# A change to a kernel

A Trainium2 kernel in raw Bass. Each change is traced through the code before it is run; then its result is given, and at the end why.

## The inputs

From the reference program:

~~~python
D_MODEL = 1024
BATCH = 1
SEQ = 256
DEPTH = 1
CHUNK = 64
NORM_EPS = 1e-5
SB_HEADS = 8
SB_HEAD_DIM = 64
SB_WIDTH = SB_HEADS * SB_HEAD_DIM
Q_BLOCK = 128
POOL_WINDOWS = (2, 4, 8, 16)
POOL_GROUPS = len(POOL_WINDOWS)
POOL_GROUP_DIM = 128
POOL_WIDTH = POOL_GROUPS * POOL_GROUP_DIM
MIX_WIDTH = SB_WIDTH + POOL_WIDTH
IN_PROJ_WIDTH = 3 * SB_WIDTH + POOL_WIDTH
N_EXPERTS = 32
TOP_K = 4
D_FF = D_MODEL
SWIGLU_LIMIT = 7.0
SWIGLU_ALPHA = 1.702
EXPERT_BLOCK = 256
kernel_name = "stickbreak_pool_hybrid_moe"
_drawn_inputs = setup_inputs
def setup_inputs(seed: int = 0) -> dict:
    key = jax.random.key(seed)
    ks = jax.random.split(key, 17)
    f32 = jnp.float32
    nrm = lambda k, shape, s: jax.random.normal(k, shape, f32) * s
    L = DEPTH
    return {
        "x": jax.random.normal(ks[0], (BATCH, SEQ, D_MODEL), f32),
        "norm1_g": 1.0 + nrm(ks[1], (L, D_MODEL), 0.02),
        "w_in": nrm(ks[2], (L, D_MODEL, IN_PROJ_WIDTH), D_MODEL ** -0.5),
        "sb_norm_g": 1.0 + nrm(ks[3], (L, SB_WIDTH), 0.02),
        "w_pool": nrm(ks[4], (L, POOL_GROUPS, POOL_GROUP_DIM, POOL_GROUP_DIM), POOL_GROUP_DIM ** -0.5),
        "pool_scale": 1.0 + nrm(ks[5], (L, POOL_GROUPS, POOL_GROUP_DIM), 0.02),
        "w_out": nrm(ks[6], (L, MIX_WIDTH, D_MODEL), MIX_WIDTH ** -0.5),
        "norm2_g": 1.0 + nrm(ks[7], (L, D_MODEL), 0.02),
        "w_router": nrm(ks[8], (L, D_MODEL, N_EXPERTS), D_MODEL ** -0.5),
        "b_router": nrm(ks[9], (L, N_EXPERTS), 0.01),
        "w_gate_up": nrm(ks[10], (L, N_EXPERTS, D_MODEL, 2 * D_FF), D_MODEL ** -0.5),
        "b_gate_up": nrm(ks[11], (L, N_EXPERTS, 2 * D_FF), 0.02),
        "w_down": nrm(ks[12], (L, N_EXPERTS, D_FF, D_MODEL), D_FF ** -0.5),
        "b_down": nrm(ks[13], (L, N_EXPERTS, D_MODEL), 0.02),
        "final_norm_g": 1.0 + nrm(ks[14], (D_MODEL,), 0.02),
    }
def setup_inputs(seed=0):
    import zlib
    import numpy as np
    out = dict(_drawn_inputs(seed))
    spreads = {}
    factors = {'b_router': 2.869, 'b_gate_up': 6.653, 'b_down': 7.547, 'final_norm_g': 2.869}
    for name, (base, spread) in spreads.items():
        noise = np.random.default_rng([zlib.crc32(name.encode()), seed]).standard_normal(out[name].shape)
        drawn = base * np.exp(spread * noise) if base else spread * noise
        out[name] = __import__('jax').numpy.asarray(drawn.astype(out[name].dtype))
    for name, factor in factors.items():
        out[name] = (out[name] * factor).astype(out[name].dtype)
    return out
~~~

## The kernel

This version passes the check below. Parts that the changes do not touch are left out, as marked.

~~~python
from contextlib import ExitStack
import concourse.bass as bass
from concourse import mybir
F32 = mybir.dt.float32
I32 = mybir.dt.int32
BF16 = mybir.dt.bfloat16
ALU = mybir.AluOpType
ACT = mybir.ActivationFunctionType
AX_X = mybir.AxisListType.X
P = 128
EPS = 1e-5
TOP_K = 4
WINDOWS = (2, 4, 8, 16)
LIMIT = 7.0
ALPHA = 1.702
SLOTS = 64
SENTINEL = 2.0e38
TAKEN = 3.0e38
def build(nc, x, norm1_g, w_in, sb_norm_g, w_pool, pool_scale, w_out, norm2_g, w_router, b_router,
          w_gate_up, b_gate_up, w_down, b_down, final_norm_g, out):
    _, S, D = x.shape
    NIN = w_in.shape[2]
    _, NE, _, F2 = w_gate_up.shape
    F = F2 // 2
    SBW = sb_norm_g.shape[1]
    _, NG, GC, _ = w_pool.shape
    HD = 64
    TT = S // P
    KD = D // P
    KF = F // P
    NPAIR = SBW // P
    HALF = 512
    assert (S, D, F, NIN, NE, SBW, NG, GC) == (256, 1024, 1024, 2048, 32, 512, 4, 128)
    CHUNK = 2048
    RING = 16
    UP_CHUNKS = KD
    DOWN_CHUNKS = KF // 2
    PER_EXPERT = UP_CHUNKS + DOWN_CHUNKS
    BODY = 4
    NBODY = NE // BODY
    PER_BODY = BODY * PER_EXPERT
    EXTRA = 3
    PLACES = RING + EXTRA
    ORDER = [*range(12, 16), *range(0, 8), *range(RING, PLACES), *range(8, 12)]
    FIRST_PLACES = [ORDER[n % PLACES] for n in range(PER_BODY)]
    NEXT_SLOT = next(p for p in ORDER[PER_BODY % PLACES:] if p < RING)
    assert PER_BODY % RING == 0 and UP_CHUNKS == 8 and DOWN_CHUNKS == 4
    def slot_of(n, first=False):
        return FIRST_PLACES[n] if first else (NEXT_SLOT + n) % RING
# ... lines 50 to 58 left out
    with ExitStack() as ctx:
        def sb(name, shape, dt=F32):
            return ctx.enter_context(nc.sbuf_tensor(name, shape, dt))
        def sem(name):
            return ctx.enter_context(nc.semaphore(name))
# ... lines 64 to 69 left out
        xres = sb("xres", [P, TT, D])
        xn = sb("xn", [P, TT, D])
        area = sb("area", [P, 10240])
        def part(lo, n, a=None):
            v = area[:, lo:lo + n]
            return v if a is None else v.rearrange("p (a b) -> p a b", a=a)
        hT = part(0, KD * S, KD)
        mixT = [xn[:, 1, S * j:S * (j + 1)] for j in range(4)] + [part(S * j, S) for j in range(4)]
        qkT = part(2048, 2048, 8)
        vtok = part(4096, TT * SBW, TT)
        uT = part(5120, NG * (S + 16), NG)
        lw = [part(6208 + 768 * i, 768, 2) for i in range(2)]
        aw = [part(7744 + 768 * i, 768, 2) for i in range(2)]
        win = [part(9280 + 272 * i, 272) for i in range(2)]
        sq = part(9824, S)
        h2T = part(0, KD * S, KD)
        xT = [part(1024 * i, 1024, KD) for i in range(2)]
        extra = [part(2048 * (i + 1), CHUNK) for i in range(EXTRA)]
# ... lines 88 to 95 stand in the diff
        brow = sb("brow", [P, NE])
        bias = sb("bias", [P, HALF])
        row_of, sel = sb("row_of", [P, P]), sb("sel", [P, P])
        vecs = sb("vecs", [16, P])
        vecT = sb("vecT", [P, 24])
        ident = sb("ident", [P, P])
        masks = sb("masks", [P, 4 * P])
        negtri, negones, before, headmean = [masks[:, P * i:P * (i + 1)] for i in range(4)]
        pick = [masks[:, 2 * P * i:2 * P * (i + 1)].rearrange("p (a b) -> p a b", a=TT)
# ... lines 105 to 108 left out
        scat = [sb("scat0", [P, S])[:], wrouter[:].rearrange("p k e -> p (k e)")]
        iota = sb("iota", [P, S])
# ... lines 111 to 119 left out
        gate_fg = sb("gate_fg", [NE + 4, S])
        gateT, fg = gate_fg[0:NE, :], gate_fg[NE:NE + 4, :]
        rank = sb("rank", [P, TT, NE + 2])
        gtab = sb("gtab", [P, TT, NE // 2 + 1, 3])
        info = sb("info", [P, 3])
        stat = sb("stat", [P, 16])
# ... lines 126 to 132 stand in the diff
            lo = (k // 2) * 2 * P
            return src[:, lo + k % 2:lo + 2 * P:2]
        BG, BU, BY, BM = bank[4], bank[5], bank[6], bank[7]
        x_in = [sem(f"x_in{i}") for i in range(TT)]
        vecs_in = [sem(f"vecs_in{i}") for i in range(4)]
        wpool_in, wrouter_in, brow_in, bdown_in, fg_in = map(
            sem, ("wpool_in", "wrouter_in", "brow_in", "bdown_in", "fg_in"))
        wqk_in = [sem(f"wqk_in{i}") for i in range(8)]
        wv_in = [sem(f"wv_in{i}") for i in range(2)]
        wu_in = [sem(f"wu_in{i}") for i in range(2)]
        wout_in = [sem(f"wout_in{i}") for i in range(4)]
        chunk_in = [sem(f"chunk_in{i}") for i in range(PLACES)]
        bias_in = sem("bias_in")
        chunks_used = sem("chunks_used")
        gain_ok = sem("gain_ok")
        row_c, sel_ok = sem("row_c"), sem("sel_ok")
        out_done = sem("out_done")
        consts, ones_c, pool_c, iota_f, edge_c = map(sem, ("consts", "ones_c", "pool_c", "iota_f", "edge_c"))
        vec_t, vec_c = sem("vec_t"), sem("vec_c")
        warm = sem("warm")
        ssq, rtd, rinv, xn_ok = map(sem, ("ssq", "rtd", "rinv", "xn_ok"))
        tr, tr_c, tr_a, wrouter_c = map(sem, ("tr", "tr_c", "tr_a", "wrouter_c"))
        qk_ok, v_ok, u_ok, wo_half = map(sem, ("qk_ok", "v_ok", "u_ok", "wo_half"))
        q_c, k_c, v_c, v2_c, u_c = map(sem, ("q_c", "k_c", "v_c", "v2_c", "u_c"))
        win_add, win_out, mix_ok = map(sem, ("win_add", "win_out", "mix_ok"))
        z_ok, t1, t2, t3, l_add, l_ok, zc_ok, a_exp, a_ok, o_ok, o_c, sq_ok, ms_ok = map(
            sem, ("z_ok", "t1", "t2", "t3", "l_add", "l_ok", "zc_ok", "a_exp", "a_ok", "o_ok", "o_c",
                  "sq_ok", "ms_ok"))
        hs_rt, hs_inv, sbn = map(sem, ("hs_rt", "hs_inv", "sbn"))
        pool_ok, poolT_ok = sem("pool_ok"), sem("poolT_ok")
        wo_ok, x2_ok = sem("wo_ok"), sem("x2_ok")
        lg_ok, lg_c, mx, ntop, t8, mr, mask_ok, ex_ok, exm_ok, den, gate_ok = map(
            sem, ("lg_ok", "lg_c", "mx", "ntop", "t8", "mr", "mask_ok", "ex_ok", "exm_ok", "den",
                  "gate_ok"))
        maskb_ok, rank_ok, rank_c, cnt_m, flag_ok, gtab_ok, gT_ok, gT_c, bd_ok = map(
            sem, ("maskb_ok", "rank_ok", "rank_c", "cnt_m", "flag_ok", "gtab_ok", "gT_ok", "gT_c",
                  "bd_ok"))
        pick_ok, info_ok, info_c, scat_ok, ga_ok, gb_ok, xa_ok, xb_ok = map(
            sem, ("pick_ok", "info_ok", "info_c", "scat_ok", "ga_ok", "gb_ok", "xa_ok", "xb_ok"))
# ... lines 172 to 182 stand in the diff
            return ring[:, slot * CHUNK:(slot + 1) * CHUNK]
        def up_w(slot, gu, half):
            lo = gu * F + half * HALF
            return place(slot)[:, lo:lo + HALF]
        def down_w(slot, s, half):
            lo = s * D + half * HALF
            return place(slot)[:, lo:lo + HALF]
        def head_rms(j):
            return xn[:, 0, S * j:S * (j + 1)]
        block = ctx.enter_context(nc.Block())
        @block.sync
        def _(sp):
            for tt in range(TT):
                sp.dma_start(xres[:, tt, :], x[0, tt * P:(tt + 1) * P, :]).then_inc(x_in[tt], 16)
            for k in range(KD):
                sp.dma_start(w_qk[:, k, :], w_in[0, k * P:(k + 1) * P, 0:2 * SBW]).then_inc(
                    wqk_in[k], 16)
            for w, col, done in ((w_v, 2 * SBW, wv_in), (w_u, 3 * SBW, wu_in)):
                for c in range(2):
                    sp.dma_start(w[:, 4 * c:4 * c + 4, :],
                                 w_in[0, c * HALF:(c + 1) * HALF, col:col + SBW].rearrange(
                                     "(k p) n -> p k n", p=P)).then_inc(done[c], 16)
# ... lines 205 to 209 left out
            def rows_of(e, c, n):
                if c < UP_CHUNKS:
                    src = rows["wgu"][bass.ds(e * D + (c // 2) * 2 * P, 2 * P), :]
                    return src.rearrange("(p s) f -> p s f", s=2)[:, c % 2:c % 2 + n, :]
                c -= UP_CHUNKS
                src = rows["wd"][bass.ds(e * F + (c // 2) * 4 * P, 4 * P), :]
                return src.rearrange("(p s) f -> p s f", s=4)[:, 2 * (c % 2):2 * (c % 2) + 2 * n, :]
            def first_expert(e):
                for c in range(PER_EXPERT):
                    n = e * PER_EXPERT + c
                    s = slot_of(n, True)
                    if n < PLACES:
                        if 0 <= s < 4:
                            sp.wait_ge(qk_ok, 1)
                        elif 4 <= s < 6:
                            sp.wait_ge(v_ok, 1)
                        elif 6 <= s < 8:
                            sp.wait_ge(u_ok, 2)
                        elif s == RING:
                            sp.wait_ge(z_ok, NPAIR)
                        elif s > RING:
                            sp.wait_ge(o_ok, NPAIR)
                            sp.wait_ge(pool_ok, 2)
                        elif 8 <= s < 10:
                            sp.wait_ge(wo_half, 1)
                        elif 10 <= s < 12:
                            sp.wait_ge(wo_ok, 3)
                    else:
                        sp.wait_ge(chunks_used, n - (PLACES - 1))
                    src = rows_of(e, c, 1)
                    dst = place(s).rearrange("p (s f) -> p s f", s=src.shape[1])
                    sp.dma_start(dst, src).then_inc(chunk_in[s], 16)
            def load_expert(e, m0):
                for c in range(0, PER_EXPERT, 2):
                    s = slot_of(m0 + c)
                    sp.wait_ge(chunks_used, e * PER_EXPERT + (c + 1) - (RING - 1))
# ... lines 246 to 262 stand in the diff
            g.memset(ident[:], 0.0).then_inc(pool_c, 1)
            g.memset(negtri[:], -1.0).then_inc(pool_c, 1)
            g.memset(before[:], 1.0).then_inc(pool_c, 1)
            pool.wait_ge(pool_c, 3)
            g.affine_select(ident[:], ident[:], compare_op=ALU.not_equal, fill=1.0, base=0,
                            pattern=[[-1, P]], channel_multiplier=1).then_inc(consts, 1)
# ... lines 269 to 285 left out
            for gr in range(NG):
                pool.wait_ge(u_c, gr // 2 + 1)
                src = uT[:, gr, :]
                for lev in range(gr + 1):
# ... lines 290 to 294 left out
                    dst = win[lev % 2]
# ... lines 296 to 298 left out
                    src = dst
        @block.scalar
        def _(act):
# ... lines 302 to 309 left out
            for tt in range(TT):
                act.wait_ge(x_in[tt], 16)
                a.activation(xn[:, tt, :], xres[:, tt, :], ACT.Square,
                             accum_out=stat[:, tt:tt + 1]).then_inc(ssq, 1)
# ... lines 314 to 317 left out
            for tt in range(TT):
                act.wait_ge(tr, 2 * tt + 2)
                for k in range(4):
                    a.activation(hT[:, 4 + k, tt * P:(tt + 1) * P],
                                 bank[5 + 2 * tt][:, k * P:(k + 1) * P], ACT.Copy,
                                 scale=G1[:, 4 + k:5 + k]).then_inc(tr_a, 1)
# ... lines 324 to 333 left out
            for b in range(2):
                a.activation(qkT[:, 2 * b:2 * b + 2, :],
                             bank[b][:].rearrange("p (a t) -> p a t", a=2), ACT.Copy,
                             scale=float(HD) ** -0.5).then_inc(q_c, 1)
# ... lines 338 to 390 left out
            for tt in range(TT):
                act.wait_ge(x2_ok, 2 * tt + 2)
                a.activation(xn[:, tt, :], xres[:, tt, :], ACT.Square,
                             accum_out=stat[:, 4 + tt:5 + tt]).then_inc(ssq, 1)
                act.wait_ge(ssq, tt + 3)
                a.activation(stat[:, 6 + tt:7 + tt], stat[:, 4 + tt:5 + tt], ACT.Sqrt,
                             scale=1.0 / D, bias=epsc[:]).then_inc(rtd, 1)
            act.wait_ge(tr, 8)
            a.activation(h2T[:, 4:8, P:2 * P], bank[7][:].rearrange("p (k t) -> p k t", k=4),
                         ACT.Copy).then_inc(tr_a, 1)
            for tt in range(TT):
                act.wait_ge(ntop, tt + 1)
                a.activation(ex[:, tt, :], lg[:, tt, 0:NE], ACT.Exp,
# ... lines 404 to 414 stand in the diff
            with act.If(crowded):
                with act.Fori(0, NE) as e:
# ... lines 417 to 449 stand in the diff
            v.memset(ones[:], 1.0).then_inc(ones_c, 1)
            v.memset(headmean[:], 0.0).then_inc(edge_c, 1)
            dve.wait_ge(edge_c, 1)
            for h in range(2):
                v.memset(headmean[h * HD:(h + 1) * HD, h * HD:(h + 1) * HD],
                         1.0 / HD).then_inc(consts, 1)
            v.memset(negones[:], -1.0).then_inc(edge_c, 1)
            v.memset(epsc[:], EPS).then_inc(edge_c, 1)
            v.memset(rank[:], -1.0).then_inc(edge_c, 1)
# ... lines 459 to 466 left out
            for g in range(NG):
                v.tensor_scalar(edge[:, g, :], edge[:, g, :], float(WINDOWS[g]), None,
                                ALU.mult).then_inc(edge_c, 1)
            v.memset(gtab[:, :, :, 0:2], 0.0).then_inc(edge_c, 1)
            def choose_bias(e):
                return v.tensor_scalar(sel[:], row_of[:], iota[:, bass.ds(e, 1)], None,
                                       ALU.is_equal).then_inc(sel_ok, 1)
# ... lines 474 to 657 left out
            v.tensor_copy(gateT, bank[3][0:NE, 0:S]).then_inc(gT_c, 1)
            dve.wait_ge(flag_ok, 1)
            crowded = dve.value_load(flag[0:1, 0:1], min_val=0, max_val=1)
            def swiglu(n, ready, gbank, ubank, gc, uc, sg, tm, hh, before_up=None):
                dve.wait_ge(ready[0], ready[1])
                v.tensor_scalar(gatec, gbank[:], LIMIT, None, ALU.min).then_inc(gc, 1)
                if before_up is not None:
                    dve.wait_ge(before_up[0], before_up[1])
                v.tensor_scalar(upc, ubank[:], LIMIT, -LIMIT, ALU.min, ALU.max).then_inc(uc, 1)
                dve.wait_ge(gc, n)
                dve.wait_ge(uc, n)
                v.scalar_tensor_tensor(out=upc, in0=upc, scalar=1.0, in1=gatec, op0=ALU.add,
                                       op1=ALU.mult).then_inc(tm, 1)
                dve.wait_ge(tm, n)
                dve.wait_ge(sg, n)
                v.tensor_tensor(upc, upc, sig, ALU.mult).then_inc(hh, 1)
            def rows_out(e, r):
# ... lines 675 to 680 stand in the diff
                choose_bias(2 * q + 1)
                scatter_matrix(q + 1, 1 - p)
                rows_out(2 * q, 0)
                swiglu(2 * q + 2, (chunks_used, q * (2 * PER_EXPERT) + (PER_EXPERT + UP_CHUNKS)), BG, BU, gc_ok, uc_ok, sig_ok, t_ok, h_ok)
                choose_bias(2 * q + 2)
                gathered(q + 1, 1 - p, 0, ga_ok, xa_ok)
                gathered(q + 1, 1 - p, 1, gb_ok, xb_ok)
                rows_out(2 * q + 1, 1)
            with dve.If(crowded):
# ... lines 690 to 693 left out
                for tt in range(TT):
                    for hf in range(2):
                        v.tensor_copy(xn[:, tt, hf * HALF:(hf + 1) * HALF],
                                      bank[2 * tt + hf][:]).then_inc(n_acc, 1)
                with dve.Fori(0, NE) as e:
# ... lines 699 to 706 stand in the diff
                            dve.wait_ge(n_y, e + 1)
                        else:
                            dve.wait_ge(chunks_used, (e + 1) * PER_EXPERT)
                        dve.wait_ge(n_acc, e * 4 + (2 * tt + 4))
                        for hf in range(2):
                            v.scalar_tensor_tensor(
                                out=xn[:, tt, hf * HALF:(hf + 1) * HALF], in0=bank[5 + hf][:],
                                scalar=gate[:, tt, bass.ds(e, 1)],
                                in1=xn[:, tt, hf * HALF:(hf + 1) * HALF], op0=ALU.mult,
# ... lines 716 to 761 stand in the diff
            def mm(o, l, r, start=False, stop=False):
                return t.matmul(o, l, r, start=start, stop=stop, skip_group_check=True)
            def keep_warm(n):
                for _ in range(n):
                    mm(bank[3][:], ones[:], ones[:].unsqueeze(1).to_broadcast([P, 4, P]), start=True)
# ... lines 767 to 936 left out
            def add_bias(b, lo):
                mm(b[:], sel[lo:lo + 64, :], bias[lo:lo + 64, :], start=True)
# ... lines 939 to 952 left out
            def gather(q, p, kh, free, done, dst=BM, used=0):
                if free is not None:
                    pe.wait_ge(free, q + 1)
                for k in range(4):
                    for tt in range(TT):
# ... lines 958 to 960 left out
                        if used and k == 0 and tt == 0:
                            m.then_inc(chunks_used, used)
                m.then_inc(done, 1)
            add_bias(BU, 64)
            keep_warm(1)
            pe.wait_ge(pick_ok, 1)
# ... lines 967 to 969 left out
            for tt in range(TT):
                m = t.transpose(bank[3][0:NE, tt * P:(tt + 1) * P], gate[:, tt, :], ident[:])
            m.then_inc(gT_ok, 1)
            def add_b_down():
                pe.wait_ge(bdown_in, 16)
                pe.wait_ge(gT_c, 1)
                for tt in range(TT):
                    for hf in range(2):
# ... lines 978 to 986 stand in the diff
                    pe.wait_ge(chunk_in[slot & ~1], i * between + (16 * loads_of(m, False) - between))
                return slot
            def combine(q, p):
                pe.wait_ge(scat_ok, q + 1)
                pe.wait_ge(y_lo, 2 * q + 2)
                pe.wait_ge(y_hi, 2 * q + 2)
                for tt in range(TT):
                    for hf in range(2):
                        m = mm(bank[2 * tt + hf][:], scat[p][:, tt * P:(tt + 1) * P],
# ... lines 996 to 1003 stand in the diff
                               up_w(slot, gu, hf), stop=(k == KD - 1))
                return m
            pe.wait_ge(xa_ok, 1)
            for k in range(EARLY):
# ... lines 1008 to 1022 stand in the diff
                    gather(0, 0, 1, None, gb_ok, BY, EARLY)
                    pe.wait_ge(gtab_ok, 2)
                    slot_info(0, 0)
                    pe.wait_ge(xb_ok, 1)
                for k in range(EARLY if first else 0, KD):
                    up_step(i, m0 + k, body0, k, p, cols).then_inc(chunks_used, 1)
                if r % 2 == 0:
                    if not_first:
                        combine(q - 1, 1 - p)
                    else:
# ... lines 1033 to 1077 stand in the diff
                    for tt in range(TT):
                        for b in range(4):
                            lo = 64 * (b // 2)
                            col = SLOTS * (b % 2)
                            mm(bank[b][:], sel[lo:lo + 64, col:col + 1].to_broadcast([64, P]),
                               bias[lo:lo + 64, :], start=True)
# ... lines 1084 to 1109 stand in the diff
                        if tt == 0:
                            m.then_inc(n_y, 1)
                        else:
# ... lines 1113 to 1135 stand in the diff
    import numpy as _np
    import concourse.bacc as _bacc
    from concourse import mybir as _mybir
    from concourse.bass_utils import run_bass_kernel_spmd as _run
    nc = _bacc.Bacc("TRN2", target_bir_lowering=False, num_devices=1)
    arrays, args = {}, []
    for name in _INS:
        a = _np.ascontiguousarray(inputs[name])
        arrays[f"in_{name}_dram"] = a
        args.append(nc.dram_tensor(f"in_{name}_dram", a.shape, _mybir.dt.from_np(a.dtype),
                                   kind="ExternalInput").ap())
    shape = tuple(inputs["x"].shape)
# ... lines 1148 to 1151 left out
~~~

## The check

Each version is built for the chip and then run in the instruction-level simulator with its race detector on. The run must end, and the outputs must be finite and agree with the reference within bounds. A version can fail by a data race, a semaphore race, a deadlock, NaN or inf, wrong values, a read of memory that it has not written, or a refusal by the build. The simulator fills memory that was never written with NaN and refuses most reads of bytes that still belong to an earlier tile.

## Change 1, to the kernel above

~~~diff
--- before.py
+++ after.py
@@ -88,8 +88,12 @@
         gatec, upc, sig = [part(8192 + HALF * i, HALF) for i in range(3)]
         hidT = part(9728, HALF, 4)
         g2rows = part(7744, 2 * P)[0:4, :]
+        fgrow = part(2048, D)
         wide = sb("wide", [P, D])
         ypair = wide[:]
+        def ylast(r, half):
+            c = HALF * (r ^ half)
+            return wide[half * SLOTS:(half + 1) * SLOTS, c:c + HALF]
         hidT_all = wide[:].rearrange("p (a b) -> p a b", a=KF)
         wpool = sb("wpool", [P, NG, GC])
         wrouter = sb("wrouter", [P, KD, NE])
@@ -126,7 +130,9 @@
         epsc = sb("epsc", [P, 1])
         most = sb("most", [1, 2])
         flag = sb("flag", [1, 1], I32)
-        bank = [ctx.enter_context(nc.psum_tensor(f"bank{i}", [P, HALF], F32)) for i in range(8)]
+        acc = ctx.enter_context(nc.psum_tensor("acc", [P, TT, D], F32))
+        bank = [acc[:, b // 2, (b % 2) * HALF:(b % 2 + 1) * HALF] for b in range(4)]
+        bank += [ctx.enter_context(nc.psum_tensor(f"bank{i}", [P, HALF], F32)) for i in range(4, 8)]
         G1, SBG, PSC = vecT[:, 0:8], vecT[:, 8:12], vecT[:, 12:16]
         G2 = vecT[:, 16:24]
         def d_step(src, k):
@@ -172,11 +178,10 @@
         gc_ok, uc_ok, sig_ok, t_ok, h_ok, hT_ok, hT_c, y_lo, y_hi, comb_ok = map(
             sem, ("gc_ok", "uc_ok", "sig_ok", "t_ok", "h_ok", "hT_ok", "hT_c",
                   "y_lo", "y_hi", "comb_ok"))
-        n_up, n_gc, n_uc, n_sig, n_t, n_h, n_hT, n_hTc, n_y, n_acc = map(
-            sem, ("n_up", "n_gc", "n_uc", "n_sig", "n_t", "n_h", "n_hT", "n_hTc", "n_y",
-                  "n_acc"))
-        last_ok, sum_ok, fsq, fadd, frt, finv, fin = map(
-            sem, ("last_ok", "sum_ok", "fsq", "fadd", "frt", "finv", "fin"))
+        n_up, n_y, n_acc = map(sem, ("n_up", "n_y", "n_acc"))
+        gain_c, comb30, y30, y31, sum_ok, fsq, frt, finv, fmul, fin, fin_a = map(
+            sem, ("gain_c", "comb30", "y30", "y31", "sum_ok", "fsq", "frt", "finv", "fmul", "fin",
+                  "fin_a"))
         def place(slot):
             if slot >= RING:
                 return extra[slot - RING]
@@ -246,17 +251,26 @@
                     src = rows_of(e, c, 2)
                     dst = ring[:, s * CHUNK:(s + 2) * CHUNK].rearrange("p (s f) -> p s f", s=src.shape[1])
                     sp.dma_start(dst, src).then_inc(chunk_in[s], 16)
+            def load_last(e, m0):
+                for c in range(PER_EXPERT):
+                    s = slot_of(m0 + c)
+                    sp.wait_ge(chunks_used, e * PER_EXPERT + c - (RING - 1))
+                    src = rows_of(e, c, 1)
+                    dst = place(s).rearrange("p (s f) -> p s f", s=src.shape[1])
+                    sp.dma_start(dst, src).then_inc(chunk_in[s], 16)
             for r in range(BODY):
                 first_expert(r)
-            with sp.Fori(1, NBODY) as i:
+            with sp.Fori(1, NBODY - 1) as i:
                 for r in range(BODY):
                     load_expert(i * BODY + r, r * PER_EXPERT)
-            for n in range(4):
-                tt, c = n // 2, (n % 2) * HALF
-                sp.wait_ge(fin, n + 1)
-                sp.dma_start(out[0, tt * P:(tt + 1) * P, c:c + HALF],
-                             xn[:, tt, c:c + HALF]).then_inc(out_done, 16)
-            sp.wait_ge(out_done, 64)
+            for r in range(BODY - 1):
+                load_expert(NE - BODY + r, r * PER_EXPERT)
+            load_last(NE - 1, (BODY - 1) * PER_EXPERT)
+            sp.wait_ge(fin, 1)
+            sp.dma_start(out[0, 0:P, :], xn[:, 0, :]).then_inc(out_done, 16)
+            sp.wait_ge(fin, 2)
+            sp.dma_start(out[0, P:2 * P, 0:HALF], xn[:, 1, 0:HALF]).then_inc(out_done, 16)
+            sp.wait_ge(out_done, 48)
         @block.gpsimd
         def _(pool):
             g = nc.gpsimd
@@ -404,11 +418,18 @@
                              bias=negtop[:, tt:tt + 1]).then_inc(ex_ok, 1)
             act.wait_ge(flag_ok, 1)
             crowded = act.value_load(flag[0:1, 0:1], min_val=0, max_val=1)
-            def fast_expert(e, r):
+            def last_gains():
+                for c in (1, 0):
+                    act.wait_ge(gain_ok, 2 - c)
+                    a.activation(fgrow[:, c * HALF:(c + 1) * HALF], (BU, BM)[c][:], ACT.Copy).then_inc(
+                        gain_c, 1)
+            def fast_hidden(e):
                 act.wait_ge(gc_ok, e + 1)
                 a.activation(sig, gatec, ACT.Sigmoid, scale=ALPHA).then_inc(sig_ok, 1)
                 act.wait_ge(hT_ok, e + 1)
                 a.activation(hidT, BG[:].rearrange("p (j t) -> p j t", j=4), ACT.Copy).then_inc(hT_c, 1)
+            def fast_expert(e, r):
+                fast_hidden(e)
                 act.wait_ge(chunks_used, (e + 1) * PER_EXPERT)
                 lo = (r % 2) * SLOTS
                 a.activation(ypair[lo:lo + SLOTS, 0:HALF], BY[0:SLOTS, :], ACT.Copy).then_inc(y_lo, 1)
@@ -417,33 +438,39 @@
                     for tt in range(TT):
                         for hf in range(2):
                             n = e * 4 + (2 * tt + hf + 1)
-                            act.wait_ge(n_gc, n)
-                            a.activation(sig, gatec, ACT.Sigmoid, scale=ALPHA).then_inc(n_sig, 1)
-                            act.wait_ge(n_hT, n)
+                            act.wait_ge(gc_ok, n)
+                            a.activation(sig, gatec, ACT.Sigmoid, scale=ALPHA).then_inc(sig_ok, 1)
+                            act.wait_ge(hT_ok, n)
                             a.activation(hidT_all[:, 4 * hf:4 * hf + 4, :],
                                          BG[:].rearrange("p (j t) -> p j t", j=4),
-                                         ACT.Copy).then_inc(n_hTc, 1)
+                                         ACT.Copy).then_inc(hT_c, 1)
+                last_gains()
+                a.activation(stat[:, 15:16], epsc[:], ACT.Sqrt).then_inc(warm, 1)
             with act.Else():
-                with act.Fori(0, NE // 2) as q:
+                with act.Fori(0, NE // 2 - 1) as q:
                     for r in range(2):
                         fast_expert(q * 2 + r, r)
-            a.activation(stat[:, 15:16], epsc[:], ACT.Sqrt).then_inc(warm, 1)
-            def squares(tt, hf):
-                n = 2 * tt + hf
-                act.wait_ge(sum_ok, n + 1)
-                a.activation(xn[:, tt, hf * HALF:(hf + 1) * HALF],
-                             xres[:, tt, hf * HALF:(hf + 1) * HALF], ACT.Square,
-                             accum_out=stat[:, n:n + 1]).then_inc(fsq, 1)
-            def final_root(tt):
-                act.wait_ge(fadd, tt + 1)
+                fast_hidden(NE - 2)
+                act.wait_ge(chunks_used, (NE - 1) * PER_EXPERT)
+                a.activation(ylast(0, 0), BY[0:SLOTS, :], ACT.Copy).then_inc(y30, 1)
+                last_gains()
+                fast_hidden(NE - 1)
+                a.activation(stat[:, 15:16], epsc[:], ACT.Sqrt).then_inc(warm, 1)
+                act.wait_ge(chunks_used, NE * PER_EXPERT)
+                a.activation(ylast(1, 0), BY[0:SLOTS, :], ACT.Copy).then_inc(y31, 1)
+            for tt in range(TT):
+                act.wait_ge(sum_ok, tt + 1)
+                a.activation(xn[:, tt, :], acc[:, tt, :], ACT.Square,
+                             accum_out=stat[:, 8 + tt:9 + tt]).then_inc(fsq, 1)
+                act.wait_ge(fsq, tt + 1)
                 a.activation(stat[:, 10 + tt:11 + tt], stat[:, 8 + tt:9 + tt], ACT.Sqrt,
                              scale=1.0 / D, bias=epsc[:]).then_inc(frt, 1)
-            squares(0, 0)
-            squares(0, 1)
-            squares(1, 0)
-            final_root(0)
-            squares(1, 1)
-            final_root(1)
+            act.wait_ge(finv, 2)
+            act.wait_ge(fmul, 2)
+            a.activation(xn[:, 1, HALF:D], xres[:, 1, HALF:D], ACT.Copy,
+                         scale=stat[:, 11:12]).then_inc(fin_a, 1)
+            act.wait_ge(fin_a, 1)
+            act.dma_start(out[0, P:2 * P, HALF:D], xn[:, 1, HALF:D]).then_inc(out_done, 16)
         @block.vector
         def _(dve):
             v = nc.vector
@@ -675,6 +702,23 @@
                 dve.wait_ge(chunks_used, (e + 1) * PER_EXPERT)
                 lo = (r % 2) * SLOTS
                 v.tensor_copy(ypair[lo:lo + SLOTS, HALF:D], BY[SLOTS:P, :]).then_inc(y_hi, 1)
+            def clamped(n):
+                swiglu(n, (chunks_used, (n - 1) * PER_EXPERT + UP_CHUNKS), BG, BU, gc_ok, uc_ok, sig_ok,
+                       t_ok, h_ok)
+            def pick_twice(e, p):
+                for tt in range(TT):
+                    for r in range(2):
+                        d = v.tensor_scalar(pick[p][:, tt, r * SLOTS:(r + 1) * SLOTS],
+                                            iota[:, 1:SLOTS + 1], rank[:, tt, e:e + 1], None,
+                                            ALU.is_equal)
+                d.then_inc(pick_ok, 1)
+            def scatter_one(r, p):
+                n = NE // 2 + 1 + r
+                dve.wait_ge(info_ok, n)
+                v.tensor_copy(info[:], BM[:, 0:3]).then_inc(info_c, 1)
+                dve.wait_ge(info_c, n)
+                v.tensor_scalar(scat[p], iota[:], info[:, 2:3], info[:, r:r + 1], ALU.is_equal,
+                                ALU.mult).then_inc(scat_ok, 1)
             def fast_pair(q, p):
                 pick_rows(q + 1, 1 - p)
                 swiglu(2 * q + 1, (chunks_used, q * (2 * PER_EXPERT) + UP_CHUNKS), BG, BU, gc_ok, uc_ok, sig_ok, t_ok, h_ok)
@@ -699,8 +743,8 @@
                     for tt in range(TT):
                         for hf in range(2):
                             swiglu(e * 4 + (2 * tt + hf + 1), (n_up, e * 2 + (tt + 1)), bank[hf],
-                                   bank[2 + hf], n_gc, n_uc, n_sig, n_t, n_h,
-                                   (n_sig, e * 4 + (2 * tt + hf + 1)))
+                                   bank[2 + hf], gc_ok, uc_ok, sig_ok, t_ok, h_ok,
+                                   (sig_ok, e * 4 + (2 * tt + hf + 1)))
                         if tt == TT - 1:
                             choose_bias(e + 1)
                         if tt == 0:
@@ -716,46 +760,45 @@
                                 op1=ALU.add).then_inc(n_acc, 1)
                 dve.wait_ge(n_acc, 4 * NE + 4)
                 for tt in range(TT):
-                    for hf in range(2):
-                        v.tensor_tensor(xres[:, tt, hf * HALF:(hf + 1) * HALF],
-                                        xres[:, tt, hf * HALF:(hf + 1) * HALF],
-                                        xn[:, tt, hf * HALF:(hf + 1) * HALF],
-                                        ALU.add).then_inc(sum_ok, 1)
+                    v.tensor_tensor(acc[:, tt, :], xres[:, tt, :], xn[:, tt, :],
+                                    ALU.add).then_inc(sum_ok, 1)
             with dve.Else():
                 gathered(0, 0, 1, gb_ok, xb_ok, BY)
                 scatter_matrix(0, 0)
-                with dve.Fori(0, NE // BODY) as i:
+                with dve.Fori(0, NBODY - 1) as i:
                     for p in range(2):
                         fast_pair(i * 2 + p, p)
-                for tt in range(TT):
-                    for hf in range(2):
-                        dve.wait_ge(last_ok, 2 * tt + hf + 1)
-                        v.tensor_tensor(xres[:, tt, hf * HALF:(hf + 1) * HALF],
-                                        xres[:, tt, hf * HALF:(hf + 1) * HALF],
-                                        bank[2 * tt + hf][:], ALU.add).then_inc(sum_ok, 1)
-            def sum_squares(tt):
-                dve.wait_ge(fsq, 2 * tt + 2)
-                v.tensor_tensor(stat[:, 8 + tt:9 + tt], stat[:, 2 * tt:2 * tt + 1],
-                                stat[:, 2 * tt + 1:2 * tt + 2], ALU.add).then_inc(fadd, 1)
+                fast_pair(NE // 2 - 2, 0)
+                pick_twice(NE - 2, 0)
+                pick_twice(NE - 1, 1)
+                clamped(NE - 1)
+                choose_bias(NE - 1)
+                scatter_one(0, 1)
+                dve.wait_ge(comb_ok, NE // 2 - 1)
+                dve.wait_ge(scat_ok, NE // 2 + 1)
+                scatter_one(1, 0)
+                dve.wait_ge(chunks_used, (NE - 1) * PER_EXPERT)
+                v.tensor_copy(ylast(0, 1), BY[SLOTS:P, :]).then_inc(y30, 1)
+                clamped(NE)
+                dve.wait_ge(chunks_used, NE * PER_EXPERT)
+                v.tensor_copy(ylast(1, 1), BY[SLOTS:P, :]).then_inc(y31, 1)
+            def gained_last(tt):
+                dve.wait_ge(sum_ok, tt + 1)
+                v.tensor_tensor(xres[:, tt, :], acc[:, tt, :], fgrow, ALU.mult).then_inc(fmul, 1)
             def final_inverse(tt):
                 dve.wait_ge(frt, tt + 1)
                 v.reciprocal(stat[:, 10 + tt:11 + tt], stat[:, 10 + tt:11 + tt]).then_inc(finv, 1)
                 dve.wait_ge(finv, tt + 1)
-            def rows_final(tt, hf):
-                v.scalar_tensor_tensor(out=xn[:, tt, hf * HALF:(hf + 1) * HALF],
-                                       in0=xres[:, tt, hf * HALF:(hf + 1) * HALF],
-                                       scalar=stat[:, 10 + tt:11 + tt],
-                                       in1=(BG, BM)[hf][:], op0=ALU.mult,
-                                       op1=ALU.mult).then_inc(fin, 1)
-            dve.wait_ge(gain_ok, 1)
-            sum_squares(0)
+            dve.wait_ge(gain_c, 2)
+            gained_last(0)
             final_inverse(0)
-            rows_final(0, 0)
-            sum_squares(1)
-            rows_final(0, 1)
+            dve.wait_ge(fmul, 1)
+            v.tensor_scalar(xn[:, 0, :], xres[:, 0, :], stat[:, 10:11], None, ALU.mult).then_inc(fin, 1)
+            gained_last(1)
             final_inverse(1)
-            rows_final(1, 0)
-            rows_final(1, 1)
+            dve.wait_ge(fmul, 2)
+            v.tensor_scalar(xn[:, 1, 0:HALF], xres[:, 1, 0:HALF], stat[:, 11:12], None,
+                            ALU.mult).then_inc(fin, 1)
         @block.tensor
         def _(pe):
             t = nc.tensor
@@ -978,9 +1021,11 @@
                         m = mm(bank[2 * tt + hf][:], gateT[:, tt * P:(tt + 1) * P],
                                wide[0:NE, hf * HALF:(hf + 1) * HALF], start=True)
                 m.then_inc(bd_ok, 1)
-            def chunk_wait(i, m, first):
+            def chunk_wait(i, m, first, last=False):
                 slot = slot_of(m, first)
-                if first:
+                if last and slot % 2:
+                    pe.wait_ge(chunk_in[slot], 16 * (FIRST_PLACES.count(slot) + 1))
+                elif first:
                     pe.wait_ge(chunk_in[slot], 16 * loads_of(m, True))
                 else:
                     between = 16 * (PER_BODY // RING)
@@ -996,8 +1041,8 @@
                                ypair[:, hf * HALF:(hf + 1) * HALF])
                 m.then_inc(comb_ok, 1)
             EARLY = 4
-            def up_step(i, n, body0, k, p, cols):
-                slot = chunk_wait(i, n, body0)
+            def up_step(i, n, body0, k, p, cols, last=False):
+                slot = chunk_wait(i, n, body0, last)
                 for gu, b in ((0, BG), (1, BU)):
                     for hf in range(2):
                         m = mm(b[hf * SLOTS:(hf + 1) * SLOTS, :], xT[p][:, k, cols],
@@ -1008,15 +1053,35 @@
                 up_step(0, k, True, k, 0, slice(0, SLOTS))
             pe.wait_ge(flag_ok, 1)
             crowded = pe.value_load(flag[0:1, 0:1], min_val=0, max_val=1)
+            def add_bias_of(e):
+                pe.wait_ge(sel_ok, e + 1)
+                add_bias(BG, 0)
+                add_bias(BU, 64)
+            def turn_hidden(e):
+                pe.wait_ge(h_ok, e + 1)
+                for j in range(4):
+                    m = t.transpose(BG[:, j * P:(j + 1) * P], upc[:, j::4], ident[:])
+                m.then_inc(hT_ok, 1)
+            def down(i, e, m0, body0, last=False):
+                pe.wait_ge(hT_c, e + 1)
+                for c in range(DOWN_CHUNKS):
+                    n = m0 + UP_CHUNKS + c
+                    slot = chunk_wait(i, n, body0, last)
+                    for s in range(2):
+                        f = 2 * c + s
+                        half, j = f // 4, f % 4
+                        for hf in range(2):
+                            m = mm(BY[hf * SLOTS:(hf + 1) * SLOTS, :],
+                                   hidT[:, j, half * SLOTS:(half + 1) * SLOTS], down_w(slot, s, hf),
+                                   start=(f == 0), stop=(f == KF - 1))
+                    m.then_inc(chunks_used, 1)
             def fast_expert(i, r, q, p, body0, not_first):
                 e = 2 * q + r % 2
                 m0 = r * PER_EXPERT
                 cols = slice((r % 2) * SLOTS, (r % 2 + 1) * SLOTS)
                 first = not not_first and r == 0
                 if not first:
-                    pe.wait_ge(sel_ok, e + 1)
-                    add_bias(BG, 0)
-                    add_bias(BU, 64)
+                    add_bias_of(e)
                     if r % 2 == 0:
                         pe.wait_ge(xb_ok, q + 1)
                 else:
@@ -1033,45 +1098,85 @@
                         add_b_down()
                 else:
                     gather(q + 1, 1 - p, 0, info_c, ga_ok)
-                pe.wait_ge(h_ok, e + 1)
-                for j in range(4):
-                    m = t.transpose(BG[:, j * P:(j + 1) * P], upc[:, j::4], ident[:])
-                m.then_inc(hT_ok, 1)
+                turn_hidden(e)
                 if r % 2 == 0:
                     pe.wait_ge(pick_ok, q + 2)
                     slot_info(q + 1, 1 - p)
                 else:
                     gather(q + 1, 1 - p, 1, xa_ok, gb_ok)
-                pe.wait_ge(hT_c, e + 1)
-                for c in range(DOWN_CHUNKS):
-                    n = m0 + UP_CHUNKS + c
-                    slot = chunk_wait(i, n, body0)
-                    for s in range(2):
-                        f = 2 * c + s
-                        half, j = f // 4, f % 4
-                        for hf in range(2):
-                            m = mm(BY[hf * SLOTS:(hf + 1) * SLOTS, :],
-                                   hidT[:, j, half * SLOTS:(half + 1) * SLOTS], down_w(slot, s, hf),
-                                   start=(f == 0), stop=(f == KF - 1))
-                    m.then_inc(chunks_used, 1)
-            def final_gain():
-                pe.wait_ge(fg_in, 16)
-                for r in range(4):
-                    m = mm((BG, BM)[r // 2][:, (r % 2) * S:(r % 2 + 1) * S],
+                down(i, e, m0, body0)
+            def final_gain(c):
+                for r in (2 * c, 2 * c + 1):
+                    m = mm((BU, BM)[c][:, (r % 2) * S:(r % 2 + 1) * S],
                            ident[NE:NE + 4, NE + r:NE + r + 1].to_broadcast([4, P]), fg,
                            start=(r % 2 == 0), stop=(r % 2 == 1))
                 m.then_inc(gain_ok, 1)
-            def fast_body(i, first):
-                for r in range(BODY):
+            def fast_body(i, first, experts=BODY):
+                for r in range(experts):
                     q = i * 2 + r // 2
                     fast_expert(i, r, q, r // 2, first, not (first and r < 2))
+            def info_one(r, p):
+                n = NE // 2 + 1 + r
+                pe.wait_ge(pick_ok, n)
+                pe.wait_ge(info_c, n - 1)
+                for tt in range(TT):
+                    m = mm(BM[:, 0:3], pick[p][:, tt, :], gtab[:, tt, NE // 2 - 1, :],
+                           start=(tt == 0), stop=(tt == 1))
+                m.then_inc(info_ok, 1)
+            def combine_one(r, p, done):
+                pe.wait_ge(scat_ok, NE // 2 + 1 + r)
+                pe.wait_ge((y30, y31)[r], 2)
+                for tt in range(TT):
+                    for hf in range(2):
+                        m = mm(bank[2 * tt + hf], scat[p][hf * SLOTS:(hf + 1) * SLOTS,
+                                                          tt * P:(tt + 1) * P],
+                               ylast(r, hf), stop=(r == 1))
+                    if r == 1:
+                        m.then_inc(done, 1)
+                if r == 0:
+                    m.then_inc(done, 1)
+            def add_tokens():
+                for tt in range(TT):
+                    for hf in range(2):
+                        mm(bank[2 * tt + hf], ident[:], xres[:, tt, hf * HALF:(hf + 1) * HALF])
+            def last_pair():
+                i, q = NBODY - 1, NE // 2 - 1
+                e = NE - 2
+                add_bias_of(e)
+                pe.wait_ge(xb_ok, q + 1)
+                m0 = 2 * PER_EXPERT
+                for k in range(KD):
+                    up_step(i, m0 + k, False, k, 1, slice(0, SLOTS)).then_inc(chunks_used, 1)
+                combine(q - 1, 0)
+                turn_hidden(e)
+                info_one(0, 0)
+                down(i, e, m0, False)
+                e = NE - 1
+                add_bias_of(e)
+                m0 = 3 * PER_EXPERT
+                info_one(1, 1)
+                for k in range(KD):
+                    up_step(i, m0 + k, False, k, 1, slice(SLOTS, P), True).then_inc(chunks_used, 1)
+                    if k == 1:
+                        add_tokens()
+                    if k == 3:
+                        pe.wait_ge(info_c, NE // 2 + 2)
+                        pe.wait_ge(fg_in, 16)
+                        final_gain(1)
+                combine_one(0, 1, comb30)
+                pe.wait_ge(uc_ok, NE)
+                final_gain(0)
+                turn_hidden(e)
+                down(i, e, m0, False, True)
+                pe.wait_ge(comb30, 1)
+                combine_one(1, 0, sum_ok)
             with pe.If(crowded):
                 add_b_down()
                 for tt in range(TT):
                     turn(xn, tt)
                 pe.wait_ge(n_acc, 4)
                 pe.wait_ge(tr_c, 9)
-                def all_tokens(i, r, first):
+                def all_tokens(i, r, first, last=False):
                     e = i * BODY + r
                     m0 = r * PER_EXPERT
                     pe.wait_ge(sel_ok, e + 1)
@@ -1084,26 +1189,26 @@
                         for k in range(KD):
                             slot = slot_of(m0 + k, first)
                             if tt == 0:
-                                chunk_wait(i, m0 + k, first)
+                                chunk_wait(i, m0 + k, first, last)
                             for b in range(4):
                                 m = mm(bank[b][:], h2T[:, k, tt * P:(tt + 1) * P],
                                        up_w(slot, b // 2, b % 2), stop=(k == KD - 1))
                         m.then_inc(n_up, 1)
                         for hf in range(2):
                             n = e * 4 + (2 * tt + hf + 1)
-                            pe.wait_ge(n_h, n)
+                            pe.wait_ge(h_ok, n)
                             if hf == 1:
-                                pe.wait_ge(n_hTc, e * 4 + (2 * tt + 1))
+                                pe.wait_ge(hT_c, e * 4 + (2 * tt + 1))
                             for j in range(4):
                                 m = t.transpose(BG[:, j * P:(j + 1) * P], upc[:, j::4], ident[:])
-                            m.then_inc(n_hT, 1)
-                        pe.wait_ge(n_hTc, e * 4 + (2 * tt + 2))
+                            m.then_inc(hT_ok, 1)
+                        pe.wait_ge(hT_c, e * 4 + (2 * tt + 2))
                         pe.wait_ge(n_acc, e * 4 + (2 * tt + 4))
                         for f in range(KF):
                             n = m0 + UP_CHUNKS + f // 2
                             slot = slot_of(n, first)
                             if tt == 0 and f % 2 == 0:
-                                chunk_wait(i, n, first)
+                                chunk_wait(i, n, first, last)
                             for hf in range(2):
                                 m = mm(bank[5 + hf][:], hidT_all[:, f, :], down_w(slot, f % 2, hf),
                                        start=(f == 0), stop=(f == KF - 1))
@@ -1113,23 +1218,21 @@
                             m.then_inc(chunks_used, PER_EXPERT)
                 for r in range(BODY):
                     all_tokens(0, r, True)
-                with pe.Fori(1, NBODY) as i:
+                with pe.Fori(1, NBODY - 1) as i:
                     for r in range(BODY):
                         all_tokens(i, r, False)
-                final_gain()
+                for r in range(BODY):
+                    all_tokens(NBODY - 1, r, False, r == BODY - 1)
+                pe.wait_ge(n_acc, 4 * NE + 4)
+                pe.wait_ge(fg_in, 16)
+                final_gain(1)
+                final_gain(0)
             with pe.Else():
                 fast_body(0, True)
-                with pe.Fori(1, NBODY) as i:
+                with pe.Fori(1, NBODY - 1) as i:
                     fast_body(i, False)
-                pe.wait_ge(scat_ok, NE // 2)
-                pe.wait_ge(y_lo, NE)
-                pe.wait_ge(y_hi, NE)
-                for tt in range(TT):
-                    for hf in range(2):
-                        mm(bank[2 * tt + hf][:], scat[1][:, tt * P:(tt + 1) * P],
-                           ypair[:, hf * HALF:(hf + 1) * HALF], stop=True).then_inc(last_ok, 1)
-                pe.wait_ge(xb_ok, NE // 2 + 1)
-                final_gain()
+                fast_body(NBODY - 1, False, 2)
+                last_pair()
 _INS = ["x", "norm1_g", "w_in", "sb_norm_g", "w_pool", "pool_scale", "w_out", "norm2_g", "w_router",
         "b_router", "w_gate_up", "b_gate_up", "w_down", "b_down", "final_norm_g"]
 def kernel(**inputs):
~~~

### Trace

1. The diff, hunk by hunk.
- `fgrow` aliases `area[2048:3072]`, inside `extra[0]`. `ylast(r, half)` is `wide` partitions 64·half onward, columns from 512·(r^half).
- `acc` [128, 2, 1024] f32 is 8 KiB a partition, backing `bank[0..3]`.
- The `n_*` semaphores give way to `gc_ok`…`hT_c`; new are `gain_c, comb30, y30, y31, fmul, fin_a`.
- SP: last body peeled, `load_last` loads single chunks, three stores.
- ACT: `last_gains`, last pair peeled, final Square reads `acc[:, tt, :]`.
- DVE: `pick_twice`, `scatter_one`, `clamped`, `gained_last`.
- PE: `chunk_wait(last)`, `info_one`, `combine_one`, `add_tokens`, `last_pair`; `final_gain` writes BU and BM.

2. Slots and counts of `load_last`. PER_EXPERT=12, PER_BODY=48, PLACES=19. ORDER[10:] is 6, 7, 16…, so NEXT_SLOT=6. With m0=36, c=0..11 gives slots 10, 11, 12, 13, 14, 15, 0, 1, 2, 3, 4, 5. The earlier version loaded pairs onto even slots, so even counts are unchanged: one increment of 16 each. Odd semaphores get only first-body loads plus this one, matching `16 * (FIRST_PLACES.count(slot) + 1)`. For an even slot, `slot & ~1` is the slot itself. The SP wait `e*12 + c - 15` says that chunk n−16, the slot's previous tenant, is used. Counts agree.

3. `fgrow` over `extra[0]` (and over `qkT`). Its last use as a weight place is in the first body. ACT writes it after `gain_ok`, raised by PE matmuls far later in order. DVE reads it after `dve.wait_ge(gain_c, 2)`. Closed.

4. DVE tail against PE `last_pair` (q=15, e=30). `fast_pair` has run q=0..14: `pick_ok`=16, `info_ok`=`info_c`=`scat_ok`=16, `sel_ok`=31, `xb_ok`=16. `pick_twice` raises `pick_ok` to 17, 18; `info_one(0,0)` waits 17 and `info_c` 16; `info_one(1,1)` waits 18 and `info_c` 17. DVE order: `clamped(31)` needs `chunks_used` 368 (PE ups of e=30), `choose_bias(31)` gives `sel_ok` 32, `scatter_one(0,1)` needs `info_ok` 17, then `comb_ok` 15 from `combine(14, 0)`, `scatter_one(1,0)` needs `info_ok` 18. PE reaches `info_one(1,1)` after `down` of e=30, which needs `hT_c` 31 from ACT and its chunks from SP, and `add_bias_of(31)`. DVE then copies `ylast(0,1)` at 372, already met. No cycle.

5. Are `pick[0]`, `pick[1]` free at `pick_twice`? `pick[1]` was read by the gathers for q=15; `gathered(15, 1, 1, gb_ok, xb_ok)` takes `gb_ok` and precedes on DVE (its body is left out). `pick[0]` was read by earlier PE matmuls, so the same wait covers them. `slot_info(15)` is covered by `info_ok` 16.

6. `scat[1]` rewrite in `scatter_one(0,1)`: its last writer was `scatter_matrix(15, 1)` in `fast_pair(14)`, body left out; its last reader `combine(13, 1)`. Same-engine write after write: the writer raised `scat_ok` 16. Between lie `swiglu` waits on later DVE instructions (`t_ok`, `gc_ok`), which place it behind. The `info` overwrite: in `scatter_one(1,0)` `dve.wait_ge(scat_ok, 17)` guards it; `comb_ok` 15 guards `scat[0]`.

7. `wide` quarters. `ylast(0,0)`: partitions 0–63, columns 0–511; `ylast(0,1)`: 64–127, 512–1023; `ylast(1,0)`: 0–63, 512–1023; `ylast(1,1)`: 64–127, 0–511. All disjoint. The previous reader, `combine(14,0)`, precedes the matmul that makes `chunks_used` 372; the Trainium skill, page "TensorE: Matmul & The Clock Gate", states that matmuls complete in program order. BY reuse: `down(31)` with `start` overwrites BY after `combine_one(0,…)` waited `y30` 2. ACT reads BY partitions 0–63, DVE 64–127: different quadrants, and the DVE copy now keeps its partitions.

8. Values of the last pair. `pick_twice(30,0)` puts expert 30's slots in both column halves, so `info_one` yields identical rows on partitions s and 64+s. `info[:, r]` selects the gate of expert 30+r from `gtab[:, tt, 15, :]`. `combine_one` contracts 64 partitions of `scat[p]` at 64·hf against `ylast(r, hf)` at the same base, into `bank[2tt+hf]`. BY partitions 64·hf hold output half hf, consistent. `add_tokens` adds `xres` by identity without `start`; bits were set by `add_b_down` with `start=True`, so it accumulates.

9. Row tiles and banks. In `combine_one` hf=0 uses rows 0–63 into banks 0, 2 and hf=1 rows 64–127 into banks 1, 3, so the two row tiles never share a bank within the call, and r=0 and r=1 keep the mapping, with `pe.wait_ge(comb30, 1)` besides. The neighbours: `final_gain(1)` (rows 32–35) writes BM after `info_c` 18, which implies `info_one(1,1)` completed; the full-row ups that follow write BG, BU. `final_gain(0)` writes BU after `pe.wait_ge(uc_ok, 32)`: DVE has read BU, and `clamped(32)` waited 380, so the ups completed. `add_tokens` (full rows) into banks 0–3 at k=1 is followed by 24 matmuls before `combine_one(0)`; no semaphore wait names those four matmuls directly. PE waits `info_c` 18, `scat_ok` 17, `y30` 2 stem from earlier matmuls. Its rows overlap both half tiles, and matmuls run in order, so the skill's warning about concurrent row tiles does not plainly apply; this remains the softest place.

10. PSUM readers. ACT copies BM at `gain_ok` 1, BU at 2; no later PE write to either. ACT order: `last_gains` precedes `fast_hidden(31)`. `final_gain(0)` needs `uc_ok` 32, raised before DVE waits on `sig_ok` 32, so ACT proceeds to Sigmoid and no cycle forms. `gatec`, `sig` keep their chain.

11. Final stage: who reads `acc`? ACT: `act.wait_ge(sum_ok, tt + 1)` then Square of `acc[:, tt, :]`. DVE `gained_last(tt)`: `dve.wait_ge(sum_ok, tt + 1)` then `tensor_tensor(xres, acc[:, tt, :], fgrow)`. For tt=0 both are released by the same increment, `sum_ok` 1. DVE's only earlier waits are `gain_c` 2 and `chunks_used` 384; it waits `frt` only afterwards in `final_inverse(0)`. ACT waits on nothing from DVE until `finv` 2. So ACT and DVE read banks 0 and 1, all quadrants, with nothing ordering them. The Trainium skill, page "PSUM — Partial Sum Buffer", states that two engines on one bank and quadrant collide, ScalarE read against VectorE read included. For tt=1 the same holds on banks 2, 3: `gained_last(1)` follows `frt` 1, while ACT starts Square(1) straight after Sqrt(0). The removed code had DVE alone read those banks, and ACT read `xres` in SBUF. This unordered pair exists on every schedule.

12. Remaining places. `xres` overwrite follows `sum_ok`, later than `add_tokens`. `xn[:, 0]`: DVE writes after `frt` 1, behind `fsq` 1. ACT's last Copy waits `finv` 2, `fmul` 2. `out_done` totals 48 from three stores. PSUM totals 8 + 4·2 = 16 KiB, exactly full. Operands spanning two banks are 1024 contiguous f32; the Trainium skill, page "Advanced Engine Details and Errata", allows multi-bank reads on trn2.

13. Weighing. Counts, values and deadlock checks close. The one open fault is step 11: simultaneous ACT and DVE reads of `acc` banks 0–1, then 2–3, unordered on any schedule. The doubt is whether the detector reports read against read; the hardware rule treats it as a collision. The forecast is a PSUM bank conflict in the final stage.

Verdict before the run: it fails with a data race (chance of passing: 35 in 100).

### Result

The version failed with a data race.

~~~text
PsumBankConflict: PSUM bank conflict (core 0): Activation READ(acc) and the earlier DVE READ(acc) both use PSUM bank 0, partitions 0-31, and nothing orders them: the earlier instruction is DVE instruction #468 and engine Activation is only synchronized with DVE instructions through #467.
Prior Instruction I-1356 : DVE TensorTensor wait:S[sum_ok]>=1 out=[dt.float32@xres_set:[[2048, 128], [1, 1024]]] in=[dt.float32@acc_set:[[2048, 128], [1, 1024]], dt.float32@area_set+2048:[[10240, 128], [1, 1024]]] op=AluOpType.mult  update:S[fmul]++1
Current Instruction I-744 : ACT Activation wait:S[sum_ok]>=1 out=[dt.float32@xn_set:[[2048, 128], [1, 1024]], dt.float32@stat_set+8:[[16, 128], [1, 1]]] in=[dt.float32@acc_set:[[2048, 128], [1, 1024]], 0, 1, 0] func=ActivationFunctionType.Square  update:S[fsq]++1
~~~

## Trying a fix

Step 11 found this fault: DVE #468 is `gained_last` reading `acc` on `sum_ok` 1, and Activation's Square reads bank 0, partitions 0-31, on the same wait. Each DVE read must follow the Square of its `tt`, which `fsq` marks; tt=1 needs it too.

~~~diff
--- before.py
+++ after.py
@@ -785,4 +785,5 @@
             def gained_last(tt):
                 dve.wait_ge(sum_ok, tt + 1)
+                dve.wait_ge(fsq, tt + 1)
                 v.tensor_tensor(xres[:, tt, :], acc[:, tt, :], fgrow, ALU.mult).then_inc(fmul, 1)
             def final_inverse(tt):
~~~

`fsq` 1 and 2 complete after the Squares of banks 0-1 and 2-3, so each DVE multiply follows ACT's read of its banks; Square(1) beside `gained_last(0)` uses other banks. ACT needs nothing from DVE's final stage before `fsq` 2, so no cycle forms, and both increments come in order from ACT. The remaining risk is a fault hidden behind this one, such as in the final copy or the stores, which close on reading. Chance of passing: 88 in 100.

The patched version passed the check.

The pass confirms that the wait on `fsq` orders both Squares before the DVE multiplies; the patched version was not run on a chip. It cures the fault and gives up the overlap of the two engines on one `tt`. "Each DVE read must follow the Square of its `tt`" is too strong: either order serves, so `act.wait_ge(fmul, tt + 1)` before the Square is another place.

## Why change 1 failed

The deciding rule is in the message and in the Trainium skill, page "PSUM — Partial Sum Buffer": two engines must not use one bank and quadrant at once, reads against reads included. In the earlier kernel ACT squared `xres` in SBUF after DVE's adds raised `sum_ok`, so in the final stage it never met DVE on these banks.

On a chip the two reads could collide: the same page reports a `PSUM_COLLISION` error and mostly wrong data for colliding readers (not run on a chip).

The trace in hindsight. Step 11 decided it; the message settles step 13's doubt about reads against reads. The tt=1 pair on banks 2, 3 was not reported; the patched version orders it through `fsq` 2. Three slips. Step 1, "SP: last body peeled, `load_last` loads single chunks, three stores": SP issues two of the stores and ACT the third; also, of the `n_*` semaphores, `n_up`, `n_y` and `n_acc` stay. Step 9, "followed by 24 matmuls before `combine_one(0)`": k=2..7 give 24, `final_gain(1)` adds 2, so 26. Step 11, "DVE's only earlier waits are `gain_c` 2 and `chunks_used` 384": `clamped(NE)` also waits on `sig_ok` 32, which precedes the Square and orders nothing here. Steps 4 to 6 rested on left-out bodies (`pick_rows`, `gathered`, `scatter_matrix`). Step 9's row-tile doubt stays open for the chip.

To carry over. When a change moves a result into PSUM and lets both ScalarE and VectorE read it, list every engine's reads and writes of each bank and quadrant, and check that any two engines that share one are ordered, one behind the other; two waits on the producer's same count order nothing between them, and reads collide with reads. Accesses in different banks or different quadrants need no such order.
